# A change to a kernel

A Trainium2 kernel in raw Bass. Each change is traced through the code before it is run; then its result is given, and at the end why.

## The inputs

From the reference program:

~~~python
D_MODEL = 1024
BATCH = 1
SEQ = 512
DEPTH = 1
N_MEM = 256
D_MIX = D_MODEL
D_HYENA = D_MIX // 2
HYENA_GROUPS = 8
HYENA_ORDER = 2
D_MLSTM = D_MIX - D_HYENA
MLSTM_HEADS = 4
MLSTM_HEAD_DIM = D_MLSTM // MLSTM_HEADS
MLSTM_CHUNK = 64
FILTER_BANDS = 16
FILTER_EMB = 1 + 2 * FILTER_BANDS
FILTER_HIDDEN = 64
FILTER_DIRS = 2
FILTER_CH = HYENA_ORDER * FILTER_DIRS * D_HYENA
FILTER_OUT_SCALE = 0.05
DECAY_TARGET = 1e-2
SHORT_DECAY_PCT = 0.3
LONG_DECAY_PCT = 1.5
XATTN_HEADS = 4
XATTN_HEAD_DIM = D_MODEL // XATTN_HEADS
D_FF = 4 * D_MODEL
EPS = 1e-6
HY_COLS = (HYENA_ORDER + 1) * D_HYENA
ML_QK_COLS = 2 * D_MLSTM
ML_GATE_COLS = 4 * MLSTM_HEADS
D_IN_PROJ = HY_COLS + ML_QK_COLS + 2 * D_MLSTM + ML_GATE_COLS
CHUNK = 64
CONV_WIDTH = D_MODEL
CONV_GROUPS = 16
CONV_K = 3
LRU_WIDTH = D_MODEL
LRU_HEADS = 16
LRU_HEAD_DIM = LRU_WIDTH // LRU_HEADS
LRU_CONV_K = 4
LRU_C = 8.0
D_FF_2 = ((-(-8 * D_MODEL // 3)) + 255) // 256 * 256
RMS_EPS = 1e-6
def setup_inputs(seed=0):
    out = dict(first_inputs(seed))
    for name, value in second_inputs(seed + 1).items():
        if name != "x":
            out[name + "_2"] = value
    return out
def setup_inputs(seed=0):
    import zlib
    import numpy as np
    out = dict(_drawn_inputs(seed))
    spreads = {}
    factors = {'hy_filt_freq1': 8.0,
     'hy_filt_freq2': 8.0,
     'hy_norm_g': 4.124,
     'ml_conv_b': 4.245,
     'ml_norm_g': 3.862,
     'norm_x_g': 8.0,
     'norm_mem_g': 8.0,
     'norm_ff_g': 2.793,
     'lru_ba_2': 24.096,
     'lru_bx_2': 8.0,
     'gate_bias_2': 8.0,
     'ln2_g_2': 4.804}
    for name, (base, spread) in spreads.items():
        noise = np.random.default_rng([zlib.crc32(name.encode()), seed]).standard_normal(out[name].shape)
        drawn = base * np.exp(spread * noise) if base else spread * noise
        out[name] = jnp.asarray(drawn.astype(out[name].dtype))
    for name, factor in factors.items():
        out[name] = (out[name] * factor).astype(out[name].dtype)
    return out
~~~

## The kernel

This version passes the check below. Parts that the changes do not touch are left out, as marked.

~~~python
import math
from contextlib import ExitStack
import numpy as np
import concourse.bass as bass
from concourse import mybir
F32 = mybir.dt.float32
F32R = mybir.dt.float32r
ALU = mybir.AluOpType
ACT = mybir.ActivationFunctionType
AX = mybir.AxisListType
P = 128
T = 512
TT = T // P
HALF = T // 2
D = 1024
KT = D // P
MEM = 256
EPS = 1e-6
RING = 4
STRIP = 8 * P
N_SPEC, N_VO, N_QK, N_GATE, N_Z, N_HY = 5, 8, 8, 1, 12, 4
N_KV, N_SQ, N_FF, N_IN, N_MG, N_FFN = 16, 8, 64, 48, 32, 68
S_KV = 0
S_SPEC = S_KV + N_KV
S_VO = S_SPEC + N_SPEC
S_QK = S_VO + N_VO
S_GATE = S_QK + N_QK
S_Z = S_GATE + N_GATE
S_HY = S_Z + N_Z
S_WOUT = S_HY + 2 * N_HY
S_WQ = S_WOUT + N_SQ
S_XO = S_WQ + N_SQ
S_FF = S_XO + N_SQ
S_IN = S_FF + N_FF
S_MG = S_IN + N_IN
S_WO2 = S_MG + N_MG
S_FFN = S_WO2 + N_SQ
N_STRIPS = S_FFN + N_FFN
E_SPEC = N_KV
E_VO = E_SPEC + N_SPEC
E_QK = E_VO + N_VO
E_GATE = E_QK + N_QK
E_Z = E_GATE + N_GATE
E_HY = E_Z + N_Z
E_WOUT = E_HY + 8
E_WQ = E_WOUT + N_SQ
E_XO = E_WQ + N_SQ
E_FF = E_XO + N_SQ
E_IN = E_FF + N_FF
E_MG = E_IN + N_IN
E_WO2 = E_MG + N_MG
E_FFN = E_WO2 + N_SQ
HY_ORDER = (("F", 0), ("F", 1), ("F", 2), ("I", 0), ("F", 3), ("I", 1), ("I", 2), ("I", 3))
TAPS_AFTER = (3, 6, 9, 13)
STEPS = 4 * 2 * TT
BLOCKS = N_Z * KT
BLOCKS_FIRST = 3 * KT
FFN_CHUNKS = (8, 8, 6)
COLUMNS = (("mix_g", 8), ("tc0", 12), ("tc1", 12), ("tc2", 12), ("tcb", 12), ("qc0", 8), ("qc1", 8), ("qc2", 8),
# ... lines 60 to 63 left out
COL = {}
# ... lines 65 to 68 left out
NCOL = 304
assert _n <= NCOL
KB = 1024
SBUF0 = 16512
def blocks_after(step):
    return BLOCKS_FIRST + (BLOCKS - BLOCKS_FIRST) * (step + 1) // STEPS
def first_step(blocks):
    return next(n for n in range(STEPS) if blocks_after(n) >= blocks)
class Chain:
    def __init__(self, eng, sem):
        self.eng, self.sem, self.n, self.off = eng, sem, 0, 0
    def add(self, ins):
        ins.then_inc(self.sem, 1)
        self.n += 1
    def sync(self):
        self.eng.wait_ge(self.sem, self.off + self.n)
    def loop(self, times, per):
        return _ChainLoop(self, times, per)
class _ChainLoop:
    def __init__(self, chain, times, per):
        self.chain, self.times, self.per = chain, times, per
    def __enter__(self):
        self.cm = self.chain.eng.Fori(0, self.times)
        i = self.cm.__enter__()
        self.n0, self.off0 = self.chain.n, self.chain.off
        self.chain.off = self.off0 + i * self.per
        return i
    def __exit__(self, *exc):
        c = self.chain
        if exc[0] is None:
            assert c.n - self.n0 == self.per, (c.n - self.n0, self.per)
        c.off = self.off0
        c.n = self.n0 + self.per * self.times
        return self.cm.__exit__(*exc)
def build(nc, A, out):
    ctx = ExitStack()
    with ctx:
        def at(name, cols, offset, dt=F32):
            return nc.alloc_sbuf_tensor_at("m_" + name, [P, cols], dt, offset=SBUF0 + offset)
        def sem(name):
            return ctx.enter_context(nc.semaphore(name))
# ... lines 110 to 113 left out
        XH = at("XH", KT * T, 64 * KB, F32R)
        XL = at("XL", KT * T, 80 * KB, F32R)
        YH = at("YH", KT * T, 160 * KB, F32R)
        YL = at("YL", KT * T, 176 * KB, F32R)
# ... lines 118 to 128 left out
        HB = at("HB", 2 * T, 184 * KB + 128)
        TM = at("TM", 16 * T, 96 * KB)
        VX = at("VX", 4 * TT * (P + 1), 128 * KB)
        QK = at("QK", 8 * T, 136 * KB + 128)
# ... lines 133 to 135 left out
        W = at("W", 2 * 10 * P, 32 * KB)
# ... lines 137 to 143 left out
        ZH = at("ZH", TT * T, 136 * KB + 128, F32R)
        ZL = at("ZL", TT * T, 144 * KB + 128, F32R)
        QH = at("QH", 8 * T, 120 * KB, F32R)
        QL = at("QL", 8 * T, 32 * KB, F32R)
# ... lines 148 to 153 left out
        NH = at("NH", KT * MEM, 160 * KB, F32R)
        NL = at("NL", KT * MEM, 168 * KB, F32R)
        K = at("K", KT * MEM, 48 * KB)
        V = at("V", 2 * D, 56 * KB)
        Q = at("Q", KT * T, 136 * KB)
        PR = at("PR", 2 * TT * MEM, 112 * KB)
        PT = at("PT", 2 * T, 120 * KB)
        FH = at("FH", 8 * T, 112 * KB, F32R)
        FL = at("FL", 8 * T, 128 * KB, F32R)
        AH = at("AH", KT * T, 48 * KB, F32R)
        AL = at("AL", KT * T, 112 * KB, F32R)
        BH = at("BH", KT * T, 128 * KB, F32R)
        BL = at("BL", KT * T, 144 * KB, F32R)
# ... lines 167 to 172 left out
        e1 = at("e1", T, 192 * KB + 5632)
# ... lines 174 to 179 left out
        rstd = at("rstd", T, small + 7712)
        s0 = at("s0", T, small + 9760)
        s1 = at("s1", T, small + 11808)
        acc = at("acc", T, small + 13856)
        misc = at("misc", 80, small + 15904)
        def col(name, k=0, rows=P):
            return const[0:rows, COL[name] + k:COL[name] + k + 1]
        def dcol(name, k):
            return const[:, bass.ds(k + COL[name], 1)]
        ps = ctx.enter_context(nc.psum_tensor("ps", [P, 8, T], F32))
        def tile(buf, k):
            return buf[:, k * T:(k + 1) * T]
        def tap(kind, half, k):
            n = (kind * 2 + half) * 2 * TT + k
            return tile(taps[0], n) if n < 28 else tile(taps[(n - 28) // 2 + 1], n % 2)
        def dtile(buf, k):
            return buf[:, bass.ds(k * T, T)]
        def f(ap):
            return ap.bitcast(F32)
# ... lines 199 to 202 left out
        evac = sem("evac")
# ... lines 204 to 222 left out
        norm_all = sem("norm_all")
        norm_inv = sem("norm_inv")
        norm_two = sem("norm_two")
        norm_rstd = sem("norm_rstd")
# ... lines 227 to 291 left out
        def causal(n):
            d, j = n // TT % 2, n % TT
            return slice(0, (j + 1) * P) if d else slice(j * P, T)
        def weights(n, tt=None):
            d, j, r = n // TT % 2, n % TT, causal(n)
            at0 = P * (10 + j * (j + 1) // 2) if d else P * (TT * j - j * (j - 1) // 2)
            if tt is None:
                return W[:, at0:at0 + r.stop - r.start]
            return W[:, at0 + tt * P - r.start:at0 + (tt + 1) * P - r.start]
# ... lines 301 to 303 left out
            def load(n, slot):
                sp.dma_start(raw[:, slot * STRIP:(slot + 1) * STRIP], A["strips"][n]).then_inc(landed[slot], 16)
# ... lines 306 to 324 left out
            def low(slot):
                c = slice(slot * STRIP, (slot + 1) * STRIP)
                nc.gpsimd.tensor_tensor(w_lo[:, c], raw[:, c], f(w_hi[:, c]), ALU.subtract).then_inc(lo_ready, 1)
            def lows(first, end):
                full, rest = divmod(end - first, RING)
                if full:
                    with pool.Fori(0, full) as i:
                        for u in range(RING):
                            pool.wait_ge(hi_ready, i * RING + (first + u + 1))
                            low((first + u) % RING)
                for n in range(end - rest, end):
                    pool.wait_ge(hi_ready, n + 1)
                    low(n % RING)
# ... lines 338 to 348 left out
        def _(pe):
            def three(dst, slot, k, xh, xl, first, last):
                c = slice(slot * STRIP + k * P, slot * STRIP + (k + 1) * P)
                pe.matmul(dst, w_hi[:, c], xh, start=first, stop=False)
                pe.matmul(dst, w_hi[:, c], xl, start=False, stop=False)
                return pe.matmul(dst, w_lo[:, c], xh, start=False, stop=last)
            def strip(n, slot, bank, xh, xl, kt=KT, taken=None, needs=None, counts=None, width=T):
                pe.wait_ge(lo_ready, n + 1)
                if taken is not None:
                    pe.wait_ge(evac, taken)
                if needs is not None:
                    pe.wait_ge(*needs)
                for k in range(kt):
                    if counts is not None:
                        pe.wait_ge(counts[0], counts[1] + (k + 1))
                    mm = three(ps[:, bank, 0:width], slot, k, xh[:, k * width:(k + 1) * width],
                               xl[:, k * width:(k + 1) * width], k == 0, k == kt - 1)
                mm.then_inc(pe_done, 1)
            def square(s_first, e_first, xh, xl, ready=None, second=None):
                for u in range(N_SQ):
                    strip(s_first + u, (s_first + u) % RING, u % 4, xh, xl, taken=e_first + u - 3,
                          counts=ready if u == 0 else None)
                    if u == 0 and second is not None:
                        norm(second)
            def norm(n):
                pe.wait_ge(norm_sum, n)
                pe.matmul(ps[:, 7, :], ones, acc[:], start=True, stop=True).then_inc(norm_all, 1)
            pe.wait_ge(ld_filt, 32)
            pe.matmul(ps[0:64, 4, :], feat[0:33, T:T + 64], feat[0:33, 0:T], start=True, stop=True).then_inc(f_hid, 1)
            for n in range(N_KV):
# ... lines 379 to 395 left out
                if n == 0:
                    pe.wait_ge(mem_sqr, 1)
                    for k in range(KT):
                        mm = pe.matmul(ps[:, 7, 0:MEM], ones, mem_sq[:, k * MEM:(k + 1) * MEM],
                                       start=(k == 0), stop=(k == KT - 1))
                    mm.then_inc(norm_all, 1)
                    pe.wait_ge(f_sin, 1)
                    pe.matmul(ps[0:64, 5, :], feat[0:64, T + 64:T + 128], hid[0:64, :], start=True, stop=True
                              ).then_inc(f_hid, 1)
                if n == 3:
                    pe.wait_ge(norm_rstd, 1)
                    for mt in range(2):
                        mm = pe.matmul(ps[:, 6, mt:mt + 1], rstd[0:1, mt * P:(mt + 1) * P], ones[0:1, 0:1],
# ... lines 409 to 438 left out
            def transposed(bank, b):
                for tt in range(TT):
                    mm = pe.transpose(ps[:, bank, tt * P:(tt + 1) * P], cbuf[:, b * T + tt * P:b * T + (tt + 1) * P],
                                      ident)
                return mm
            def turn(m):
                pe.wait_ge(evac, E_VO + m + 1)
                if m >= 2:
                    pe.wait_ge(vo_kept, m - 1)
                transposed(4 + m % 2, m % 2).then_inc(t_done, 1)
# ... lines 449 to 455 left out
            def z_turn(m):
                pe.wait_ge(z_conv, m + 1)
                if m:
                    pe.wait_ge(z_kept, m)
                else:
                    pe.wait_ge(vo_kept, N_VO)
                transposed(4, 0).then_inc(z_turned, 1)
            def blocks(first, end):
                for b in range(first, end):
                    m, k = divmod(b, KT)
                    n = S_Z + m
                    if k == 0:
                        pe.wait_ge(lo_ready, n + 1)
                        pe.wait_ge(evac, E_Z + m - 1)
                    if k == 4 and m:
                        z_turn(m - 1)
                    mm = three(ps[:, 2 + m % 2, :], n % RING, k, tile(XH, k), tile(XL, k), k == 0, k == KT - 1)
                    if k == KT - 1:
                        mm.then_inc(pe_done, 1)
# ... lines 475 to 487 left out
            def row(unit):
                if unit:
                    pe.wait_ge(m_arg, TT * unit)
                hd, d = divmod(unit, 2)
                pe.matmul(ps[:, 5, :], sel[0:4, hd * P:(hd + 1) * P], gM[0:4, d * T:(d + 1) * T],
                          start=True, stop=True).then_inc(m_row, 1)
# ... lines 494 to 523 left out
            def back(first, tiles, count0):
                for q in range(4):
                    b = 6 + q % 2
                    if q >= 2:
                        pe.wait_ge(mixed, count0 + q - 1)
                    for tt in range(TT):
                        c = (first + q) * T + tt * P
                        mm = pe.transpose(ps[:, b, tt * P:(tt + 1) * P], TM[:, c:c + P], ident)
                    mm.then_inc(y_back, 1)
# ... lines 533 to 574 left out
                for k in range(4):
                    if u == 0:
                        pe.wait_ge(mixed, 4 + k + 1)
                    mm = three(ps[:, u, :], (S_WOUT + u) % RING, k, tile(XH, k), tile(XL, k), False, k == 3)
                mm.then_inc(pe_done, 1)
            for u in range(4, N_SQ):
                strip(S_WOUT + u, (S_WOUT + u) % RING, u - 4, XH, XL, taken=E_WOUT + u - 3)
            square(S_WQ, E_WQ, YH, YL, (x_ready, KT), second=2)
            def scores(hd):
                if hd >= 2:
                    pe.wait_ge(s_exp, TT * (hd - 1))
                for tt in range(TT):
                    for dt in range(2):
                        c = 2 * hd + dt
                        mm = pe.matmul(ps[:, (hd % 2) * 6 + tt // 2, (tt % 2) * MEM:(tt % 2 + 1) * MEM],
                                       Q[:, c * T + tt * P:c * T + (tt + 1) * P], K[:, c * MEM:(c + 1) * MEM],
                                       start=(dt == 0), stop=(dt == 1))
                    mm.then_inc(s_done, 1)
            pe.wait_ge(evac, E_XO)
            scores(0)
            for hd in range(4):
                if hd < 3:
                    scores(hd + 1)
                pe.wait_ge(s_prob, hd + 1)
                if hd >= 1:
                    pe.wait_ge(s_tcopy, hd)
                for mt in range(2):
                    for tt in range(TT):
                        c = (hd % 2) * TT * MEM + tt * MEM + mt * P
                        mm = pe.transpose(ps[:, 2 + mt, tt * P:(tt + 1) * P], PR[:, c:c + P], ident)
                mm.then_inc(s_t, 1)
                pe.wait_ge(s_tcopy, hd + 1)
                if hd >= 1:
                    pe.wait_ge(o_pair, 2 * hd)
                for dt in range(2):
                    for mt in range(2):
                        c = mt * D + (2 * hd + dt) * P
                        mm = pe.matmul(ps[:, 4 + dt, :], V[:, c:c + P], PT[:, mt * T:(mt + 1) * T],
                                       start=(mt == 0), stop=(mt == 1))
                    mm.then_inc(s_o, 1)
            square(S_XO, E_XO, XH, XL, (o_pair, 0))
            def ff_up(c, i):
                for u in range(4):
                    first = isinstance(c, int) and i == 0 and u == 0
                    strip(c * 16 + i * 4 + (S_FF + u), (S_FF + u) % RING, u, YH, YL,
                          taken=c * 16 + i * 4 + (E_FF + u - 3), counts=(x_ready, 2 * KT) if first else None)
                    if first:
                        norm(3)
            def ff_down(c):
                with pe.Fori(0, 2) as i:
                    for u in range(4):
                        strip(c * 16 + i * 4 + (S_FF + 8 + u), (S_FF + u) % RING, u, FH, FL,
                              taken=c * 16 + i * 4 + (E_FF + 8 + u - 3), counts=(hidden, c * 8) if u == 0 else None)
# ... lines 628 to 634 left out
            def in_turn(i):
                for v in range(2):
                    for u in range(6):
# ... lines 638 to 646 left out
                        s = (S_IN + w) % RING
                        pe.wait_ge(lo_ready, i * 12 + (S_IN + w + 1))
                        pe.wait_ge(u_pair, i * 2 + (v + 1))
                        pe.wait_ge(evac, i * 12 + (E_IN + w - 3))
# ... lines 651 to 680 left out
        def _(act):
            def high(n, slot, count):
                act.wait_ge(landed[slot], count * 16)
                c = slice(slot * STRIP, (slot + 1) * STRIP)
                act.activation(w_hi[:, c], raw[:, c], ACT.Copy).then_inc(hi_ready, 1)
            def ahead(n):
                m = n + 3
                if m < N_STRIPS:
                    high(m, m % RING, m // RING + 1)
            def ahead_in(turn, per, n):
                m = n + 3
                high(None, m % RING, turn * (per // RING) + (m // RING + 1))
            def root(n, dst=rstd):
                act.wait_ge(norm_inv, n + 1)
                c = slice(0, MEM if n == 0 else T)
                act.activation(dst[:, c], s0[:, c], ACT.Sqrt).then_inc(norm_rstd, 1)
            def squares(first, times):
                with act.Fori(0, times) as i:
                    for u in range(4):
                        ahead_in(i, 4, first + u)
# ... lines 701 to 757 left out
            with act.Fori(0, N_QK // 4) as i:
                for u in range(4):
                    ahead_in(i, 4, S_QK + u)
                    act.wait_ge(conv, i * 4 + (u + 1))
                    act.wait_ge(norm_rstd, 2)
                    act.activation(dtile(QK, i * 4 + u), cbuf[:, (u % 2) * T:(u % 2 + 1) * T], ACT.Silu
                                   ).then_inc(qk_free, 1)
# ... lines 765 to 773 left out
            def keep(m):
                act.wait_ge(z_turned, m + 1)
                act.activation(tile(TM, m), ps[:, 4, :], ACT.Copy).then_inc(z_kept, 1)
# ... lines 777 to 801 left out
            def product_high(o, j):
                act.wait_ge(q_sum, o * TT + j + 1)
                b = (j % 2) * 2
                act.activation(QH[:, 2 * j * T:(2 * j + 2) * T], qs[:, b * T:(b + 2) * T], ACT.Copy
                               ).then_inc(q_hi, 1)
# ... lines 807 to 837 left out
            root(2)
            squares(S_WQ, N_SQ // 4)
            def exps(hd):
                b = hd % 2
                act.wait_ge(s_max, hd + 1)
                if hd >= 2:
                    act.wait_ge(s_t, hd - 1)
                for tt in range(TT):
                    c = b * TT * MEM + tt * MEM
                    act.activation(PR[:, c:c + MEM], ps[:, b * 6 + tt // 2, (tt % 2) * MEM:(tt % 2 + 1) * MEM],
                                   ACT.Exp, bias=misc[:, b * 16 + 4 + tt:b * 16 + 5 + tt], scale=1.0 / 16,
                                   accum_out=misc[:, b * 16 + 8 + tt:b * 16 + 9 + tt]).then_inc(s_exp, 1)
            exps(0)
            for hd in range(4):
                if hd < 3:
                    exps(hd + 1)
                act.wait_ge(s_t, hd + 1)
                act.activation(PT[:], ps[:, 2:4, :].rearrange("p a b -> p (a b)"), ACT.Copy).then_inc(s_tcopy, 1)
            squares(S_XO, N_SQ // 4)
            root(3)
            act.wait_ge(sp_in, 1)
            act.activation(misc[:, 8:16], misc[:, 0:8], ACT.Exp, scale=-1.0).then_inc(sp_exp, 1)
            squares(S_FF, N_FF // 4)
            root(4, acc)
            root(5, e1)
            with act.Fori(0, 4) as i:
                for v in range(2):
                    for u in range(6):
                        ahead_in(i, 12, S_IN + v * 6 + u)
                        if u == 2:
                            act.wait_ge(evac, i * 12 + (E_IN + v * 6 + 3))
                            act.activation(t2[6][:], t2[6][:], ACT.Sigmoid).then_inc(achain, 1)
                            act.activation(t2[7][:], t2[7][:], ACT.Sigmoid).then_inc(lru_s, 1)
                        if u == 3:
                            act.wait_ge(lru_l, i * 2 + (v + 1))
                            act.activation(t2[8][:], t2[6][:], ACT.Exp).then_inc(achain, 1)
                            act.activation(t2[9][:], t2[6][:], ACT.Tanh, scale=-1.0).then_inc(lru_e, 1)
                        if u == 4:
                            act.wait_ge(lru_q, i * 2 + (v + 1))
                            act.activation(t2[10][:], s0[:], ACT.Sqrt).then_inc(lru_r, 1)
                        if u == 5:
                            act.wait_ge(evac, i * 12 + (E_IN + v * 6 + 6))
                            act.activation(t2[5][:], t2[4][:], ACT.Gelu_apprx_tanh).then_inc(gelu_out, 1)
            with act.Fori(0, KT) as m:
                for u in range(4):
                    ahead_in(m, 4, S_MG + u)
                    if u % 2 == 0:
                        act.wait_ge(mg_in, m * 2 + (u // 2 + 1))
                        act.activation((s0, s1)[u // 2][:], (s0, s1)[u // 2][:], ACT.Sigmoid).then_inc(mg_sig, 1)
            squares(S_WO2, N_SQ // 4)
            root(6)
            s, e = S_FFN, E_FFN
            for n, size in enumerate(FFN_CHUNKS):
# ... lines 891 to 906 left out
        def _(dve):
            ch = Chain(dve, dchain)
            def split(dh, dl, src, scale, done, n_done=1):
                ch.add(dve.tensor_scalar(dh, src, scale, None, ALU.mult))
                ch.sync()
                dve.scalar_tensor_tensor(dl, src, scale, f(dh), ALU.mult, ALU.subtract).then_inc(done, 1)
            def norm_start(n):
                dve.wait_ge(norm_all, n + 1)
                ch.add(dve.tensor_scalar(s1[:], ps[:, 7, :], 1.0 / D, EPS, ALU.mult, ALU.add))
                ch.sync()
                dve.reciprocal(s0[:], s1[:]).then_inc(norm_inv, 1)
            def norm(n, root=None):
                norm_start(n)
                dve.wait_ge(norm_rstd, (n if root is None else root) + 1)
            def add_squares(src, to=acc):
                ch.add(dve.tensor_tensor(s1[:], src, src, ALU.mult))
                ch.sync()
                ch.add(dve.tensor_tensor(to[:], to[:], s1[:], ALU.add))
            TWO_PI = 2 * math.pi
# ... lines 926 to 928 left out
            MAGIC = 1.5 * 2 ** 23
# ... lines 930 to 968 left out
            def low_taps(q):
                tt, o = divmod(q, 2)
                k = o * TT + tt
                dve.wait_ge(f_hi, q + 1)
                ch.add(dve.tensor_tensor(tap(0, 1, k), tile(sd[q % 2], 0), f(tap(0, 0, k)), ALU.subtract))
                dve.tensor_tensor(tap(1, 1, k), tile(sd[q % 2], 1), f(tap(1, 0, k)), ALU.subtract).then_inc(f_pair, 1)
# ... lines 975 to 982 left out
            dve.wait_ge(f_arg, 2)
            dve.wait_ge(norm_all, 1)
            ch.add(dve.tensor_scalar(s1[:, 0:MEM], ps[:, 7, 0:MEM], 1.0 / D, EPS, ALU.mult, ALU.add))
            ch.sync()
            dve.reciprocal(s0[:, 0:MEM], s1[:, 0:MEM]).then_inc(norm_inv, 1)
            dve.wait_ge(norm_rstd, 1)
            for n in range(N_KV):
                dve.wait_ge(pe_done, n + 1)
# ... lines 991 to 1028 left out
            with ch.loop(N_QK // 4, 8) as i:
                for u in range(4):
                    m = i * 4 + u
                    dve.wait_ge(pe_done, i * 4 + (S_QK + u + 1))
                    dve.tensor_tensor(pbuf[:, 1:T + 1], ps[:, u, :], rstd[:], ALU.mult).then_inc(evac, 1)
                    dve.wait_ge(evac, i * 4 + (E_QK + u + 1))
                    ch.add(dve.tensor_scalar(s0[:], pbuf[:, 1:T + 1], dcol("qc1", m), dcol("qcb", m),
# ... lines 1036 to 1044 left out
            def z_convolved(m):
                dve.wait_ge(pe_done, S_Z + m + 1)
                if m:
                    dve.wait_ge(z_conv, m)
                dve.tensor_tensor(pbuf[:, 1:T + 1], ps[:, 2 + m % 2, :], rstd[:], ALU.mult).then_inc(evac, 1)
                dve.wait_ge(evac, E_Z + m + 1)
                ch.add(dve.tensor_scalar(czA[:], pbuf[:, 1:T + 1], col("tc1", m), col("tcb", m), ALU.mult, ALU.add))
# ... lines 1052 to 1085 left out
            def rows(buf, d):
                r = buf[g, d * T:(d + 1) * T]
                return r[:, ::-1] if d else r
# ... lines 1089 to 1104 left out
            def arg(n):
                hd, d, j = n // (2 * TT), n // TT % 2, n % TT
                dve.wait_ge(m_row, n // TT + 1)
                c = (d * TT + j) * 4 + hd
                dve.tensor_scalar((s0, s1)[n % 2][:, causal(n)], ps[:, 5, causal(n)], misc[:, c:c + 1], 0.0,
                                  ALU.add, ALU.min).then_inc(m_arg, 1)
            def weigh(n):
                unit, d, j = n // TT, n // TT % 2, n % TT
                e = (s0, s1)[n % 2]
                dve.wait_ge(m_exp, n + 1)
                c = slice(j * P, (j + 1) * P)
                ch.add(dve.tensor_tensor(e[:, c], e[:, c], tri[d], ALU.mult))
                ch.sync()
                dve.wait_ge(m_qk, n + 1)
                if unit >= 2:
                    dve.wait_ge(m_out, unit - 1)
                dve.scalar_tensor_tensor(weights(n), ps[:, n % 2, causal(n)], float(P) ** -0.5, e[:, causal(n)],
                                         ALU.mult, ALU.mult).then_inc(m_w, 1)
# ... lines 1123 to 1171 left out
            def tview(first, tt):
                return TM[:, first * T:(first + 4) * T].rearrange("p (j t c) -> p j t c", j=4, t=TT)[:, :, tt, :]
            def v3(ap):
                return ap.rearrange("p (j c) -> p j c", c=P)
            def z_pairs():
                for k in range(2):
                    for half, (x, op) in enumerate(((s0, ALU.add), (s1, ALU.subtract))):
                        ch.add(dve.tensor_tensor(v3(x[:]), tview(0, k), tview(0, 2 + k), op))
                    ch.sync()
                    for half, x in enumerate((s0, s1)):
                        ch.add(dve.tensor_copy(tile(ZH, half * 2 + k), x[:]))
                    ch.sync()
                    ch.add(dve.tensor_tensor(tile(ZL, k), s0[:], f(tile(ZH, k)), ALU.subtract))
                    dve.tensor_tensor(tile(ZL, 2 + k), s1[:], f(tile(ZH, 2 + k)), ALU.subtract).then_inc(z_ready, 1)
                    z_pairs.n += 1
                    dve.wait_ge(z_ready, z_pairs.n)
# ... lines 1188 to 1193 left out
            ch.sync()
            dve.reciprocal(misc[:, 16:32], misc[:, 16:32]).then_inc(n_inv, 1)
            dve.wait_ge(n_root, 1)
            for hd in range(4):
# ... lines 1198 to 1208 left out
            def skip_product(o):
                for tt in range(TT):
                    ch.add(dve.tensor_tensor(tview(0, tt), tview(0, tt), v3(skip[:, o * T:(o + 1) * T]), ALU.mult))
# ... lines 1212 to 1266 left out
            ch.sync()
            dve.reciprocal(misc[:, 32:64], misc[:, 0:32]).then_inc(n_inv, 1)
            dve.wait_ge(n_root, 2)
            for tt in range(TT):
# ... lines 1271 to 1306 left out
            with dve.Fori(0, 2) as i:
                for u in range(4):
                    dve.wait_ge(pe_done, i * 4 + (S_WQ + u + 1))
                    dve.tensor_tensor(Q[:, bass.ds(i * (4 * T) + u * T, T)], ps[:, u, :], rstd[:], ALU.mult
                                      ).then_inc(evac, 1)
            def maxima(hd):
                dve.wait_ge(s_done, TT * (hd + 1))
                m = hd % 2 * 16
                ch.sync()
                for b in range(2):
                    ch.add(dve.tensor_reduce(misc[:, m + 2 * b:m + 2 * b + 2],
                                             ps[:, (hd % 2) * 6 + b, :].rearrange("p (a c) -> p a c", a=2),
                                             AX.X, ALU.max))
                ch.sync()
                dve.tensor_scalar(misc[:, m + 4:m + 8], misc[:, m:m + 4], -1.0 / 16, None, ALU.mult
                                  ).then_inc(s_max, 1)
            def outputs_pair(hd):
                for dt in range(2):
                    k = 2 * hd + dt
                    dve.wait_ge(s_o, k + 1)
                    split(tile(XH, k), tile(XL, k), ps[:, 4 + dt, :], 1.0, o_pair)
            maxima(0)
            for hd in range(4):
                if hd < 3:
                    maxima(hd + 1)
                m = hd % 2 * 16
                dve.wait_ge(s_exp, TT * (hd + 1))
                ch.add(dve.reciprocal(misc[:, m + 12:m + 16], misc[:, m + 8:m + 12]))
                ch.sync()
                for tt in range(TT):
                    c = hd % 2 * TT * MEM + tt * MEM
                    x = PR[:, c:c + MEM]
                    ins = dve.tensor_scalar(x, x, misc[:, m + 12 + tt:m + 13 + tt], None, ALU.mult)
                    if tt < TT - 1:
                        ch.add(ins)
                ins.then_inc(s_prob, 1)
                if hd:
                    outputs_pair(hd - 1)
            outputs_pair(3)
            residual(S_XO, E_XO, "ff_g", YH, YL)
            norm(3)
            lam = const[:, COL["lam"]:COL["lam"] + 8]
            m = [misc[:, 8 * i:8 * i + 8] for i in range(8)]
            dve.scalar_tensor_tensor(m[0], lam, -1.0, lam, ALU.mult, ALU.max).then_inc(sp_in, 1)
            dve.wait_ge(sp_exp, 1)
            ch.add(dve.tensor_scalar(m[2], m[1], 2.0, None, ALU.add))
# ... lines 1353 to 1378 left out
            def hidden_chunk(c):
                with ch.loop(2, 8) as i:
                    for u in range(4):
                        dve.wait_ge(pe_done, c * 16 + i * 4 + (S_FF + u + 1))
                        dve.scalar_tensor_tensor(s0[:], ps[:, u, :], 0.0, rstd[:], ALU.max, ALU.mult
                                                 ).then_inc(evac, 1)
                        dve.wait_ge(evac, c * 16 + i * 4 + (E_FF + u + 1))
                        ch.add(dve.tensor_tensor(s1[:], s0[:], s0[:], ALU.mult))
                        ch.sync()
                        split(FH[:, bass.ds(i * (4 * T) + u * T, T)], FL[:, bass.ds(i * (4 * T) + u * T, T)], s1[:],
                              1.0, hidden)
                        dve.wait_ge(hidden, c * 8 + i * 4 + (u + 1))
            with ch.loop(3, 16) as c:
                hidden_chunk(c)
                with dve.Fori(0, 2) as i:
                    for u in range(4):
                        hm = h[:, bass.ds(i * (4 * T) + u * T, T)]
                        dve.wait_ge(pe_done, c * 16 + i * 4 + (S_FF + 8 + u + 1))
                        dve.tensor_tensor(hm, hm, ps[:, u, :], ALU.add).then_inc(evac, 1)
            hidden_chunk(3)
            ch.add(dve.memset(acc[:], 0.0))
            ch.add(dve.memset(e0[:], 0.0))
            with ch.loop(2, 6 * 4) as i:
                for u in range(4):
# ... lines 1403 to 1405 left out
                    dve.wait_ge(pe_done, i * 4 + (S_FF + n + 1))
                    dve.tensor_tensor(hm, hm, ps[:, u, :], ALU.add).then_inc(evac, 1)
                    dve.wait_ge(evac, i * 4 + (E_FF + n + 1))
                    ch.sync()
                    ch.add(dve.tensor_scalar(s0[:], hm, dcol("fin_g", i * 4 + u), None, ALU.mult))
                    split(XH[:, to], XL[:, to], hm, misc[:, bass.ds(i * 4 + u, 1)], x_ready)
                    add_squares(hm)
                    ch.sync()
                    add_squares(s0[:], e0)
            ch.sync()
            dve.sem_inc(norm_sum, 1)
            norm_start(4)
            dve.wait_ge(norm_rstd, 5)
            dve.wait_ge(norm_two, 1)
            ch.add(dve.tensor_tensor(s1[:], acc[:], acc[:], ALU.mult))
            ch.sync()
            ch.add(dve.tensor_tensor(s1[:], s1[:], ps[:, 6, :], ALU.mult))
            ch.sync()
            ch.add(dve.tensor_scalar(s1[:], s1[:], 1.0 / D, EPS, ALU.mult, ALU.add))
            ch.sync()
            dve.reciprocal(s0[:], s1[:]).then_inc(norm_inv, 1)
            dve.wait_ge(norm_rstd, 6)
            ch.add(dve.tensor_tensor(rstd[:], acc[:], e1[:], ALU.mult))
            ch.add(dve.memset(pX[:, 0:3], 0.0))
            ch.add(dve.memset(pA[:, 0:2], 0.0))
            ch.sync()
            with ch.loop(4, 2 * 18) as i:
                for v in range(2):
                    mt = i * 2 + v
                    to = bass.ds(i * (2 * T) + v * T, T)
                    def result(w):
                        dve.wait_ge(pe_done, i * 12 + (S_IN + v * 6 + w + 1))
                        return ps[:, (v * 6 + w) % 4, :]
                    def taken(w):
                        dve.wait_ge(evac, i * 12 + (E_IN + v * 6 + w + 1))
                    def conv_step(dst, src, name, prev):
                        ch.sync()
                        ch.add(dve.scalar_tensor_tensor(dst[:], src, dcol(name, mt), prev[:], ALU.mult, ALU.add))
                    dve.tensor_tensor(pX[:, 3:T + 3], result(0), rstd[:], ALU.mult).then_inc(evac, 1)
                    taken(0)
                    ch.add(dve.tensor_scalar(t2[0][:], pX[:, 3:T + 3], dcol("cb3", mt), dcol("cbb", mt),
# ... lines 1447 to 1451 left out
                    split(uH[:], uL[:], t2[1][:], 1.0, u_pair)
                    dve.tensor_tensor(t2[2][:], result(1), rstd[:], ALU.mult).then_inc(evac, 1)
                    dve.wait_ge(pe_done, i * 12 + (S_IN + v * 6 + 3))
                    ch.add(dve.tensor_scalar(t2[6][:], ps[:, 4, :], dcol("ba", mt), None, ALU.add))
                    dve.tensor_scalar(t2[7][:], ps[:, 5, :], dcol("bx", mt), None, ALU.add).then_inc(evac, 1)
                    dve.tensor_tensor(t2[3][:], result(3), rstd[:], ALU.mult).then_inc(evac, 1)
                    taken(3)
                    ch.add(dve.tensor_tensor(pA[:, 2:T + 2], t2[2][:], t2[3][:], ALU.mult))
# ... lines 1460 to 1467 left out
                    ch.sync()
                    dve.tensor_tensor(t2[3][:], result(4), rstd[:], ALU.mult).then_inc(evac, 1)
                    taken(4)
                    ch.add(dve.tensor_tensor(t2[2][:], t2[3][:], t2[0][:], ALU.mult))
# ... lines 1472 to 1478 left out
                    dve.scalar_tensor_tensor(s0[:], s0[:], 1.0, t2[9][:], ALU.add, ALU.mult).then_inc(lru_q, 1)
                    dve.tensor_tensor(t2[4][:], result(5), rstd[:], ALU.mult).then_inc(evac, 1)
                    dve.wait_ge(lru_r, i * 2 + (v + 1))
                    ch.add(dve.tensor_tensor(t2[7][:], t2[7][:], t2[10][:], ALU.mult))
                    ch.sync()
                    ch.add(dve.tensor_tensor_scan(s0[:], t2[8][:], t2[7][:], 0.0, ALU.mult, ALU.add))
                    ch.sync()
                    dve.wait_ge(gelu_out, i * 2 + (v + 1))
                    ch.add(dve.tensor_tensor(t2[7][:], s0[:], t2[5][:], ALU.mult))
                    ch.sync()
                    split(BH[:, to], BL[:, to], t2[7][:], 1.0, b_ready)
                    dve.wait_ge(a_ready, i * 2 + (v + 1))
                    dve.wait_ge(b_ready, i * 2 + (v + 1))
            for k in range(KT):
                ch.add(dve.scalar_tensor_tensor(tile(h, k), tile(h, k), col("fin_g", k), acc[:], ALU.mult, ALU.mult))
            ch.sync()
            with ch.loop(KT, 3) as mt:
                for u in range(4):
                    buf = (s0, s1)[u // 2]
                    dve.wait_ge(pe_done, mt * 4 + (S_MG + u + 1))
                    if u % 2 == 0:
                        dve.tensor_tensor(buf[:], ps[:, u, :], rstd[:], ALU.mult).then_inc(evac, 1)
                        dve.wait_ge(evac, mt * 4 + (E_MG + u + 1))
                        dve.tensor_scalar(buf[:], buf[:], dcol(("gba", "gbb")[u // 2], mt), None, ALU.add
                                          ).then_inc(mg_in, 1)
                    else:
                        dve.wait_ge(mg_sig, mt * 2 + (u // 2 + 1))
                        dve.tensor_tensor((e0, e1)[u // 2][:], ps[:, u, :], buf[:], ALU.mult).then_inc(evac, 1)
                dve.wait_ge(evac, mt * 4 + (E_MG + 4))
                ch.add(dve.tensor_tensor(acc[:], e0[:], e1[:], ALU.add))
# ... lines 1509 to 1518 left out
            for size in FFN_CHUNKS:
                with ch.loop(size // 2, 4) as i:
                    for u in range(4):
                        dve.wait_ge(pe_done, i * 4 + (s + u + 1))
                        if u % 2 == 0:
                            dve.tensor_tensor(t2[u // 2][:], ps[:, u, :], rstd[:], ALU.mult).then_inc(evac, 1)
                            continue
                        dve.tensor_tensor(s0[:], ps[:, u, :], rstd[:], ALU.mult).then_inc(evac, 1)
                        dve.wait_ge(evac, i * 4 + (e + u + 1))
                        dve.wait_ge(act_out, i * 2 + (done + u // 2 + 1))
                        ch.add(dve.tensor_tensor(s1[:], s0[:], t2[u // 2][:], ALU.mult))
                        ch.sync()
                        to = bass.ds(i * (2 * T) + (u // 2) * T, T)
                        split(FH[:, to], FL[:, to], s1[:], 1.0, hidden)
                        dve.wait_ge(hidden, i * 2 + (32 + done + u // 2 + 1))
                s, e, done = s + 2 * size, e + 2 * size, done + size
                with dve.Fori(0, 2) as i:
                    for u in range(4):
                        hm = h[:, bass.ds(i * (4 * T) + u * T, T)]
                        dve.wait_ge(pe_done, i * 4 + (s + u + 1))
                        dve.tensor_tensor(hm, hm, ps[:, u, :], ALU.add).then_inc(evac, 1)
                s, e = s + 8, e + 8
            dve.wait_ge(evac, e)
            ch.sync()
            ch.add(dve.memset(acc[:], 0.0))
            for k in range(KT):
                ch.sync()
                add_squares(tile(h, k))
            ch.sync()
            dve.sem_inc(norm_sum, 1)
            norm(6, 7)
            for k in range(KT):
                dve.scalar_tensor_tensor(tile(h, k), tile(h, k), col("fin2_g", k), rstd[:], ALU.mult, ALU.mult
                                         ).then_inc(y_final, 1)
def _tables():
    n = np.arange(T)[:, None]
    k = np.concatenate([np.arange(0, T, 2), np.arange(1, T, 2)])[None, :]
# ... lines 1556 to 1566 left out
    def blk(mat, r, c):
        return mat[r * P:(r + 1) * P, c * P:(c + 1) * P]
# ... lines 1569 to 1584 left out
def kernel(**inputs):
# ... lines 1586 to 1590 left out
    def strips(w, kt=8):
        k, n = w.shape
        s = w.reshape(k // P, P, n // P, P).transpose(2, 1, 0, 3).reshape(n // P, P, k)
        if k < STRIP:
            s = np.concatenate([s, np.zeros((n // P, P, STRIP - k), w.dtype)], axis=2)
        return s
# ... lines 1597 to 1616 left out
    both = np.stack([gate, up], axis=1)
    at = 0
    for size in FFN_CHUNKS:
# ... lines 1620 to 1625 left out
    def put(name, vec, k=0):
        v = np.asarray(vec).reshape(-1, P).T
        const[:, COL[name] + k:COL[name] + k + v.shape[1]] = v
# ... lines 1629 to 1668 left out
    aps = {k: nc.dram_tensor("in_" + k, v.shape, mybir.dt.from_np(v.dtype), kind="ExternalInput").ap()
           for k, v in arrays.items()}
    out = nc.dram_tensor("out_0", (KT, P, T), F32, kind="ExternalOutput").ap()
# ... lines 1672 to 1676 left out
~~~

## The check

Each version is built for the chip and then run in the instruction-level simulator with its race detector on. The run must end, and the outputs must be finite and agree with the reference within bounds. A version can fail by a data race, a semaphore race, a deadlock, NaN or inf, wrong values, a read of memory that it has not written, or a refusal by the build. The simulator fills memory that was never written with NaN and refuses most reads of bytes that still belong to an earlier tile.

## Change 1, to the kernel above

~~~diff
--- before.py
+++ after.py
@@ -581,20 +581,22 @@
                 strip(S_WOUT + u, (S_WOUT + u) % RING, u - 4, XH, XL, taken=E_WOUT + u - 3)
             square(S_WQ, E_WQ, YH, YL, (x_ready, KT), second=2)
             def scores(hd):
-                if hd >= 2:
+                if hd == 0:
+                    pe.wait_ge(evac, E_WQ + 2)
+                elif hd == 1:
+                    pe.wait_ge(evac, E_XO)
+                else:
                     pe.wait_ge(s_exp, TT * (hd - 1))
                 for tt in range(TT):
                     for dt in range(2):
                         c = 2 * hd + dt
-                        mm = pe.matmul(ps[:, (hd % 2) * 6 + tt // 2, (tt % 2) * MEM:(tt % 2 + 1) * MEM],
+                        mm = pe.matmul(ps[:, (1 - hd % 2) * 6 + tt // 2, (tt % 2) * MEM:(tt % 2 + 1) * MEM],
                                        Q[:, c * T + tt * P:c * T + (tt + 1) * P], K[:, c * MEM:(c + 1) * MEM],
                                        start=(dt == 0), stop=(dt == 1))
                     mm.then_inc(s_done, 1)
-            pe.wait_ge(evac, E_XO)
             scores(0)
+            scores(1)
             for hd in range(4):
-                if hd < 3:
-                    scores(hd + 1)
                 pe.wait_ge(s_prob, hd + 1)
                 if hd >= 1:
                     pe.wait_ge(s_tcopy, hd)
@@ -603,6 +605,8 @@
                         c = (hd % 2) * TT * MEM + tt * MEM + mt * P
                         mm = pe.transpose(ps[:, 2 + mt, tt * P:(tt + 1) * P], PR[:, c:c + P], ident)
                 mm.then_inc(s_t, 1)
+                if hd < 2:
+                    scores(hd + 2)
                 pe.wait_ge(s_tcopy, hd + 1)
                 if hd >= 1:
                     pe.wait_ge(o_pair, 2 * hd)
@@ -844,26 +848,30 @@
                     act.wait_ge(s_t, hd - 1)
                 for tt in range(TT):
                     c = b * TT * MEM + tt * MEM
-                    act.activation(PR[:, c:c + MEM], ps[:, b * 6 + tt // 2, (tt % 2) * MEM:(tt % 2 + 1) * MEM],
+                    act.activation(PR[:, c:c + MEM], ps[:, (1 - b) * 6 + tt // 2, (tt % 2) * MEM:(tt % 2 + 1) * MEM],
                                    ACT.Exp, bias=misc[:, b * 16 + 4 + tt:b * 16 + 5 + tt], scale=1.0 / 16,
                                    accum_out=misc[:, b * 16 + 8 + tt:b * 16 + 9 + tt]).then_inc(s_exp, 1)
             exps(0)
+            exps(1)
             for hd in range(4):
-                if hd < 3:
-                    exps(hd + 1)
                 act.wait_ge(s_t, hd + 1)
                 act.activation(PT[:], ps[:, 2:4, :].rearrange("p a b -> p (a b)"), ACT.Copy).then_inc(s_tcopy, 1)
+                if hd < 2:
+                    exps(hd + 2)
             squares(S_XO, N_SQ // 4)
             root(3)
             act.wait_ge(sp_in, 1)
             act.activation(misc[:, 8:16], misc[:, 0:8], ACT.Exp, scale=-1.0).then_inc(sp_exp, 1)
             squares(S_FF, N_FF // 4)
-            root(4, acc)
-            root(5, e1)
-            with act.Fori(0, 4) as i:
+            def lru_turn(i):
                 for v in range(2):
                     for u in range(6):
-                        ahead_in(i, 12, S_IN + v * 6 + u)
+                        if isinstance(i, int):
+                            ahead(S_IN + i * 12 + v * 6 + u)
+                            if v == 0 and u == 1:
+                                root(4)
+                        else:
+                            ahead_in(i, 12, S_IN + v * 6 + u)
                         if u == 2:
                             act.wait_ge(evac, i * 12 + (E_IN + v * 6 + 3))
                             act.activation(t2[6][:], t2[6][:], ACT.Sigmoid).then_inc(achain, 1)
@@ -878,6 +886,10 @@
                         if u == 5:
                             act.wait_ge(evac, i * 12 + (E_IN + v * 6 + 6))
                             act.activation(t2[5][:], t2[4][:], ACT.Gelu_apprx_tanh).then_inc(gelu_out, 1)
+            lru_turn(0)
+            with act.Fori(1, 4) as i:
+                lru_turn(i)
+            root(5, acc)
             with act.Fori(0, KT) as m:
                 for u in range(4):
                     ahead_in(m, 4, S_MG + u)
@@ -1315,7 +1327,7 @@
                 ch.sync()
                 for b in range(2):
                     ch.add(dve.tensor_reduce(misc[:, m + 2 * b:m + 2 * b + 2],
-                                             ps[:, (hd % 2) * 6 + b, :].rearrange("p (a c) -> p a c", a=2),
+                                             ps[:, (1 - hd % 2) * 6 + b, :].rearrange("p (a c) -> p a c", a=2),
                                              AX.X, ALU.max))
                 ch.sync()
                 dve.tensor_scalar(misc[:, m + 4:m + 8], misc[:, m:m + 4], -1.0 / 16, None, ALU.mult
@@ -1326,9 +1338,8 @@
                     dve.wait_ge(s_o, k + 1)
                     split(tile(XH, k), tile(XL, k), ps[:, 4 + dt, :], 1.0, o_pair)
             maxima(0)
+            maxima(1)
             for hd in range(4):
-                if hd < 3:
-                    maxima(hd + 1)
                 m = hd % 2 * 16
                 dve.wait_ge(s_exp, TT * (hd + 1))
                 ch.add(dve.reciprocal(misc[:, m + 12:m + 16], misc[:, m + 8:m + 12]))
@@ -1340,6 +1351,8 @@
                     if tt < TT - 1:
                         ch.add(ins)
                 ins.then_inc(s_prob, 1)
+                if hd < 2:
+                    maxima(hd + 2)
                 if hd:
                     outputs_pair(hd - 1)
             outputs_pair(3)
@@ -1414,21 +1427,17 @@
                     add_squares(s0[:], e0)
             ch.sync()
             dve.sem_inc(norm_sum, 1)
-            norm_start(4)
-            dve.wait_ge(norm_rstd, 5)
+            dve.wait_ge(norm_all, 5)
+            ch.add(dve.tensor_scalar(s1[:], ps[:, 7, :], EPS / D, EPS * EPS, ALU.mult, ALU.add))
+            ch.sync()
             dve.wait_ge(norm_two, 1)
-            ch.add(dve.tensor_tensor(s1[:], acc[:], acc[:], ALU.mult))
-            ch.sync()
-            ch.add(dve.tensor_tensor(s1[:], s1[:], ps[:, 6, :], ALU.mult))
-            ch.sync()
-            ch.add(dve.tensor_scalar(s1[:], s1[:], 1.0 / D, EPS, ALU.mult, ALU.add))
-            ch.sync()
-            dve.reciprocal(s0[:], s1[:]).then_inc(norm_inv, 1)
-            dve.wait_ge(norm_rstd, 6)
-            ch.add(dve.tensor_tensor(rstd[:], acc[:], e1[:], ALU.mult))
+            ch.add(dve.scalar_tensor_tensor(acc[:], ps[:, 6, :], 1.0 / D, s1[:], ALU.mult, ALU.add))
+            ch.sync()
+            dve.reciprocal(s0[:], acc[:]).then_inc(norm_inv, 1)
             ch.add(dve.memset(pX[:, 0:3], 0.0))
             ch.add(dve.memset(pA[:, 0:2], 0.0))
             ch.sync()
+            dve.wait_ge(norm_rstd, 5)
             with ch.loop(4, 2 * 18) as i:
                 for v in range(2):
                     mt = i * 2 + v
@@ -1489,6 +1498,8 @@
                     split(BH[:, to], BL[:, to], t2[7][:], 1.0, b_ready)
                     dve.wait_ge(a_ready, i * 2 + (v + 1))
                     dve.wait_ge(b_ready, i * 2 + (v + 1))
+            norm_start(4)
+            dve.wait_ge(norm_rstd, 6)
             for k in range(KT):
                 ch.add(dve.scalar_tensor_tensor(tile(h, k), tile(h, k), col("fin_g", k), acc[:], ALU.mult, ALU.mult))
             ch.sync()
@@ -1532,18 +1543,19 @@
                         split(FH[:, to], FL[:, to], s1[:], 1.0, hidden)
                         dve.wait_ge(hidden, i * 2 + (32 + done + u // 2 + 1))
                 s, e, done = s + 2 * size, e + 2 * size, done + size
-                with dve.Fori(0, 2) as i:
+                last = size == FFN_CHUNKS[-1]
+                if last:
+                    ch.add(dve.memset(acc[:], 0.0))
+                with ch.loop(2, 8 if last else 0) as i:
                     for u in range(4):
                         hm = h[:, bass.ds(i * (4 * T) + u * T, T)]
                         dve.wait_ge(pe_done, i * 4 + (s + u + 1))
                         dve.tensor_tensor(hm, hm, ps[:, u, :], ALU.add).then_inc(evac, 1)
+                        if last:
+                            dve.wait_ge(evac, i * 4 + (e + u + 1))
+                            ch.sync()
+                            add_squares(hm)
                 s, e = s + 8, e + 8
-            dve.wait_ge(evac, e)
-            ch.sync()
-            ch.add(dve.memset(acc[:], 0.0))
-            for k in range(KT):
-                ch.sync()
-                add_squares(tile(h, k))
             ch.sync()
             dve.sem_inc(norm_sum, 1)
             norm(6, 7)
~~~

### Trace

1. The hunks, in order.
   - PE `scores`: the start waits become `evac` E_WQ+2 (hd 0), E_XO (hd 1) and `s_exp` (hd 2, 3). The banks flip, so even heads use 6/7 and odd heads 0/1. `scores(hd + 2)` moves after the transposes of hd.
   - ACT `exps`: same bank flip, two heads up front, `exps(hd + 2)` after the PT copy.
   - ACT LRU: `root(4)` writes `rstd` inside peeled turn 0, `Fori(1, 4)` runs the rest, `root(5, acc)` follows the loop.
   - DVE `maxima`: bank flip, two up front, `maxima(hd + 2)` after `s_prob`.
   - DVE double norm: algebra in `s1`, `acc`, `s0`; `norm_start(4)` moves past the LRU loop.
   - DVE FFN tail: the `acc` memset moves to just before the last down loop and `add_squares(hm)` into it, with `ch.loop(2, 8 if last else 0)`.

2. Are Q and the banks free for `scores(0)` and `scores(1)`? Head 0 reads Q tiles 0 and 1, and `evac` E_WQ+2 follows exactly those two writes. Bank 7 earlier held `norm(2)`. DVE reads it, syncs, increments `norm_inv` and waits for `norm_rstd` before any S_WQ evacuation, so E_WQ+2 implies that the read is over. Bank 6 came from `back`; PE waited `mixed` up to 8 before finishing WOUT. Head 1 writes banks 0/1, the S_WQ strip banks; E_XO = E_WQ+8 means all eight evacuations landed. Both starts are covered.

3. Trips of the heads, with semaphore values.
   - `maxima(0)` waits `s_done` 4, `maxima(1)` waits 8; ACT waits `s_max` 1, then 2, leaving `s_exp` 4, then 8.
   - DVE hd 0 gives `s_prob` 1. PE transposes into banks 2/3, giving `s_t` 1, then `scores(2)` waits `s_exp` 4 and reuses banks 6/7. `exps(0)` has read them, and `exps(0)` itself waited for `maxima(0)`.
   - `maxima(2)` waits `s_done` 12, which needs only `s_prob` 1, already given. ACT copies PT, then `exps(2)` waits `s_max` 3 and `s_t` 1.
   - DVE hd 1: `s_exp` 8, `s_prob` 2, `maxima(3)` at `s_done` 16. PE hd 1 issues `scores(3)` (needs `s_exp` 8) before its `o_pair` 2 wait, so DVE reaches `outputs_pair(0)` and releases it.
   - hd 2 needs `s_exp` 12, hd 3 needs 16; `exps(2)` and `exps(3)` supply them. The second output group of PE needs `o_pair` 2, the last 6, given by `outputs_pair(2)` during DVE hd 3.
   The waits form no cycle.

4. Can head 2 overwrite head 0's small values? Bias columns 4:8 are rewritten by `maxima(2)`, after `s_done` 12, after `s_exp` 4: the exps have read them. Columns 8:12 and PR slot 0 are rewritten by `exps(2)` after `s_t` 1, which follows `s_prob` 1 and hence the reciprocal and multiplies. Slot 1 is the same with `s_exp` 8 and `s_t` 2. PT's second copy waits `s_t` 2, a PE instruction behind head 0's output matmuls; the Trainium skill's TensorE page says that matmuls complete in program order.

5. Does `square(S_XO)` now strike live scores? Head 3 is in banks 0/1, and `taken=E_XO+u-3` does not cover them for the first strips. PE however passed `s_prob` 4, which DVE gives after `s_exp` 16, so all head-3 reads are over. Banks 2/3 are covered by `s_tcopy` 4. Banks 6/7 last held head 2, finished before `s_prob` 3, and `norm(3)` comes later.

6. Is the new norm the same number? Before: a = 1/sqrt(S1/D+EPS), rstd = a/sqrt(a²·S2/D+EPS), which is 1/sqrt(S2/D + EPS·(S1/D+EPS)). Now `s1` = S1·EPS/D + EPS², `acc` = S2/D + `s1`, and `root(4)` takes the square root of its reciprocal. They are equal. The `scalar_tensor_tensor` takes one PSUM tensor and one SBUF tensor, which VectorE allows. `acc` is overwritten after `norm_all` 5, so PE's read of it is done; `norm_two` guards bank 6; a sync precedes each dependent read.

7. Counts: `norm_inv` stood at 4; the reciprocal makes 5, `root(4)` waits for 5 and makes `norm_rstd` 5, which DVE awaits before reading `rstd`. After the loop `norm_start(4)` makes 6, `root(5, acc)` makes `norm_rstd` 6. The later `root(6)` and `norm(6, 7)` see unchanged totals. Old `rstd` readers precede the reciprocal on DVE, each with an awaited `evac`, so ACT's write is ordered. DVE next writes `s0` after `norm_rstd` 5.

8. Can ACT stall before `root(4)`? It first runs `ahead(S_IN)` and `ahead(S_IN + 1)`, landing strips S_IN+3 and S_IN+4. With a ring of four, S_IN+4 can need PE to have finished S_IN; the load's own wait is left out. Strip S_IN needs XH and earlier evacuations, none needing the new `rstd`. PE's `norm` for this point is in a left-out part; formerly it had to finish with strips only through S_IN+2 converted, so the new order supplies no less. No cycle is visible. The turn-0 counts agree: `m // RING + 1` equals the `ahead_in` form with turn 0, and turns 1 to 3 add 3 each.

9. Does bank 7 survive four LRU turns until `norm_start(4)`? In this phase DVE takes banks `(v*6+w) % 4` and gate banks 4 and 5; ACT reads only SBUF, and GpSimd cannot touch PSUM. `in_turn` is partly left out, but no printed consumer reads 6 or 7. The next `norm` matmul needs a `norm_sum` that DVE raises later. `acc` was already live across the loop in the old code, so its place is not shared there; `root(5, acc)` rewrites it before the `fin_g` loop, and `rstd` remains for MG. `e1` loses its early role and is written again in MG before use. `s0` is rewritten by MG only after `norm_rstd` 6.

10. FFN tail. `size == 6` holds only for the third chunk. `acc` was last read by PE for the earlier FFN norm; that handshake lies in left-out DVE lines, but FFN evacuations need its `rstd`. Per trip, four `add_squares` make eight chain increments, matching 8; the other chunks make 0, matching 0, with no sync inside. `e` is already advanced: the waits run e+1 to e+4 at i=0 and e+5 to e+8 at i=1, the last being the old final wait. Each `ch.sync()` covers the memset or the previous accumulation before `s1` is rewritten; `s1`'s last hidden read was awaited by `hidden`. After the loop n = n0+16, and the sync precedes `sem_inc(norm_sum, 1)`.

11. No fault was found. The riskiest new access is the late read of bank 7 by `norm_start(4)`; the printed bank choices `(v * 6 + w) % 4`, 4 and 5 keep it, with `pe.wait_ge(norm_sum, n)` holding off the next norm. What remains is the unseen part of `in_turn`. The forecast is a pass.

Verdict before the run: it passes the check (chance of passing: 88 in 100).

### Result

The version passed the check.

## Why change 1 passed

A near version failed with a data race:

~~~text
PsumBankConflict: PSUM bank conflict (core 0): PE WRITE(ps) and the earlier DVE READ(ps) both use PSUM bank 0, partitions 0-31, and nothing orders them: the earlier instruction is DVE instruction #605 and engine PE is only synchronized with DVE instructions through #604.
Prior Instruction I-7907 : DVE TensorTensor out=[dt.float32@m_Q_99_set:R[DVE_tmp_7912][[4096, 128], [1, 512]]] in=[dt.float32@ps_set:[[4096, 128], [1, 512]], dt.float32@m_rstd_127_set:[[512, 128], [1, 512]]] op=AluOpType.mult  update:S[evac]++1
[cut]
~~~

From that version to this one:

~~~diff
--- before.py
+++ after.py
@@ -582,13 +582,14 @@
             square(S_WQ, E_WQ, YH, YL, (x_ready, KT), second=2)
             def scores(hd):
-                pe.wait_ge(evac, E_WQ + 2 * (hd + 1))
-                if hd >= 2:
+                if hd == 0:
+                    pe.wait_ge(evac, E_WQ + 2)
+                elif hd == 1:
+                    pe.wait_ge(evac, E_XO)
+                else:
                     pe.wait_ge(s_exp, TT * (hd - 1))
-                elif hd == 1:
-                    pe.wait_ge(norm_inv, 3)
                 for tt in range(TT):
                     for dt in range(2):
                         c = 2 * hd + dt
-                        mm = pe.matmul(ps[:, (hd % 2) * 6 + tt // 2, (tt % 2) * MEM:(tt % 2 + 1) * MEM],
+                        mm = pe.matmul(ps[:, (1 - hd % 2) * 6 + tt // 2, (tt % 2) * MEM:(tt % 2 + 1) * MEM],
                                        Q[:, c * T + tt * P:c * T + (tt + 1) * P], K[:, c * MEM:(c + 1) * MEM],
                                        start=(dt == 0), stop=(dt == 1))
@@ -848,5 +849,5 @@
                 for tt in range(TT):
                     c = b * TT * MEM + tt * MEM
-                    act.activation(PR[:, c:c + MEM], ps[:, b * 6 + tt // 2, (tt % 2) * MEM:(tt % 2 + 1) * MEM],
+                    act.activation(PR[:, c:c + MEM], ps[:, (1 - b) * 6 + tt // 2, (tt % 2) * MEM:(tt % 2 + 1) * MEM],
                                    ACT.Exp, bias=misc[:, b * 16 + 4 + tt:b * 16 + 5 + tt], scale=1.0 / 16,
                                    accum_out=misc[:, b * 16 + 8 + tt:b * 16 + 9 + tt]).then_inc(s_exp, 1)
@@ -1327,5 +1328,5 @@
                 for b in range(2):
                     ch.add(dve.tensor_reduce(misc[:, m + 2 * b:m + 2 * b + 2],
-                                             ps[:, (hd % 2) * 6 + b, :].rearrange("p (a c) -> p a c", a=2),
+                                             ps[:, (1 - hd % 2) * 6 + b, :].rearrange("p (a c) -> p a c", a=2),
                                              AX.X, ALU.max))
                 ch.sync()
~~~

The easiest place to break was the early start of the scores. `square(S_WQ, ...)` puts its eight strips in banks `u % 4`. Strip 7 waits with `taken=e_first + u - 3`, so when PE reaches `scores(0)` it is known to follow only evacuation E_WQ+4. Strips 4 to 7 may still be unread in banks 0 to 3. Head 0 may therefore start early only outside those banks, and `(1 - hd % 2) * 6` puts it in banks 6 and 7. Head 1, in banks 0 and 1, waits `evac` E_XO, which is E_WQ+8.

The near version used `(hd % 2) * 6`, so head 0 wrote bank 0 with only E_WQ+4 behind it, from strip 7; its own wait, E_WQ+2, adds nothing. Its message names a PE write of bank 0 against DVE #605, a `TensorTensor` from `ps` into `m_Q` that increments `evac`, with PE synchronized through #604. That is likely the fifth evacuation, strip 4's, against `scores(0)`; the message does not name the PE instruction. The flip in `exps` and `maxima` keeps the readers on the same banks.

The deciding rule is in the message (nothing orders two engines on one bank), and the Trainium skill's PSUM page states it for the chip. The base kernel was protected by `pe.wait_ge(evac, E_XO)` before `scores(0)`. A chip run of either version: not run.

The trace in hindsight. Step 2 decided it: the flipped banks and E_XO = E_WQ+8 close the hazard that the near version hit. It did not note that PE already holds E_WQ+4 from strip 7, so the E_WQ+2 wait adds no further order. Step 11 ranked bank 7 under `norm_start(4)` as riskiest, while the near run points to bank 0 in `scores(0)`. Steps 2 (who reads bank 6 after `back`, and where DVE calls `norm(2)`), 8 (the load's wait, PE's norm), 9 (`in_turn`) and 10 (the FFN norm handshake) rested partly on left-out lines. The pass settles those doubts for the simulator's check; a chip run is not run.

To carry over. When a consumer's matmuls are moved ahead of the last evacuation wait, check both that their operands are written and that their destination banks are not among those the preceding strips still hold, counting the evacuations PE has actually waited for.
